# A change to a kernel

A Trainium2 kernel in raw Bass. Each change is traced through the code before it is run; then its result is given, and at the end why.

## The inputs

From the reference program:

~~~python
D_MODEL = 1024
BATCH = 1
SEQ = 512
DEPTH = 1
N_MEM = 256
GDN_HEADS = 8
GDN_DK = 128
GDN_DV = 128
GDN_KW = GDN_HEADS * GDN_DK
GDN_VW = GDN_HEADS * GDN_DV
SHORT_CONV = 4
CHUNK = 64
CONV_CH = D_MODEL
CONV_WIDTH = 31
XATTN_HEADS = 4
XATTN_HD = D_MODEL // XATTN_HEADS
D_FF = 2816
QKV_W = 2 * GDN_KW + GDN_VW
IN_SIZES = (QKV_W, GDN_VW, GDN_HEADS, GDN_HEADS, 2 * CONV_CH, 2 * D_MODEL)
IN_WIDTH = QKV_W + GDN_VW + 2 * GDN_HEADS + 2 * CONV_CH + 2 * D_MODEL
DN_ALPHA = (2 * DEPTH) ** 0.25
DN_BETA = (8 * DEPTH) ** -0.25
LN_EPS = 1e-5
RMS_EPS = 1e-6
_first_inputs = first_inputs
_narrow_inputs = first_inputs
D_MIX = 2 * D_MODEL
SSD_WIDTH = D_MIX // 2
SSD_HEAD_DIM = 64
SSD_HEADS = SSD_WIDTH // SSD_HEAD_DIM
SSD_GROUPS = 2
SSD_HPG = SSD_HEADS // SSD_GROUPS
SSD_STATE = 128
SSD_CONV = 5
SSD_CHUNK = 64
XBC_WIDTH = SSD_WIDTH + 2 * SSD_GROUPS * SSD_STATE
HG_WIDTH = D_MIX - SSD_WIDTH
HG_EXPAND = 128
HG_HEADS = HG_WIDTH // HG_EXPAND
HG_DK = HG_EXPAND
def setup_inputs(seed=0):
    out = dict(first_inputs(seed))
    for name, value in second_inputs(seed + 1).items():
        if name != "x":
            out[name + "_2"] = value
    for name, value in third_inputs(seed + 2).items():
        if name != "x":
            out[name + "_3"] = value
    return out
def setup_inputs(seed=0):
    import zlib
    import numpy as np
    out = dict(_drawn_inputs(seed))
    spreads = {}
    factors = {'d_skip_2': 62.518, 'e_sgu_ln_b_3': 2.696}
    for name, (base, spread) in spreads.items():
        noise = np.random.default_rng([zlib.crc32(name.encode()), seed]).standard_normal(out[name].shape)
        drawn = base * np.exp(spread * noise) if base else spread * noise
        out[name] = __import__('jax').numpy.asarray(drawn.astype(out[name].dtype))
    for name, factor in factors.items():
        out[name] = (out[name] * factor).astype(out[name].dtype)
    return out
~~~

## The kernel

This version passes the check below. Parts that the changes do not touch are left out, as marked.

~~~python
import math
from contextlib import ExitStack
from itertools import zip_longest
import concourse.bass as bass
from concourse import mybir
F32 = mybir.dt.float32
U32 = mybir.dt.uint32
ALU = mybir.AluOpType
ACT = mybir.ActivationFunctionType
AX = mybir.AxisListType.X
MUL, ADD, SUB, MAX, MIN = ALU.mult, ALU.add, ALU.subtract, ALU.max, ALU.min
TOK = 512
NT = 4
# ... lines 14 to 37 left out
        self.dry, self.at, self.count = True, {}, {}
# ... lines 39 to 44 left out
        self.at[step] = (sem, self.count[sem.name])
# ... lines 46 to 52 left out
class Engine:
    def __init__(self, name, eng, at):
        self.name, self.e, self.at, self.seen, self.latest = name, eng, at, {}, (None, 0)
# ... lines 56 to 65 left out
    def wait_ge(self, sem, value):
        if sem is not None and self.seen.get(sem.name, 0) < value:
            self.seen[sem.name] = value
            self.e.wait_ge(sem, value)
    def inc(self, sem, *step):
        self.at.add(sem, 1, step)
        self.latest = self.at.at[step]
        return sem
    def also(self, *step):
        self.at.at[step] = self.latest
    def fence(self, *step):
        self.at.at[("fence", self.name, *step)] = self.latest
class Turns:
# ... lines 79 to 81 left out
    def only(self, which):
        self.turn = tuple(which)
# ... lines 84 to 86 left out
    def take(self, *step, among=None):
        among = tuple(among or self.turn)
        i = self.i.get(among, 0)
        k, self.i[among] = among[i % len(among)], i + 1
        before = self.user.get(k)
        self.user[k], self.of[step] = step, k
        self.order.append((step, k, before))
        return k, before
class View:
    def __init__(self, ap):
        self.ap = ap
    def __call__(self, k):
        return self.ap[:, k, :]
# ... lines 100 to 104 left out
class Gemm:
    def __init__(self, name, W, c0, nf, nk, X, ready, tok=False, among=None):
        self.among = among
        self.name, self.W, self.c0, self.nf, self.nk, self.X, self.ready = name, W, c0, nf, nk, X, ready
        self.tok = tok
# ... lines 110 to 115 left out
def run(steps):
    for _ in steps:
        pass
def mixed(steps, aside, every):
    for k, _ in enumerate(steps):
# ... lines 121 to 125 left out
def assemble(nc, ctx, io, out):
    at = Marks()
    def sb(name, shape):
        return ctx.enter_context(nc.sbuf_tensor(name, shape, F32))
    sem = {}
    for stage in ("dense", "norm", "conv", "gdn", "mod", "xattn", "ssd", "hgrn", "even", "odd", "rwkv"):
        for q in ENGINES:
            sem[q, stage] = ctx.enter_context(nc.semaphore(f"{q}_{stage}"))
# ... lines 134 to 143 left out
    t512 = [t[:, 0:TOK] for t in T]
# ... lines 145 to 148 left out
    banks, weights = Turns(8), Turns(4)
    def mem(at_, tiles, width=TOK):
        return View(main[:, at_:at_ + tiles * width].rearrange("p (a b) -> p a b", b=width))
# ... lines 152 to 165 left out
    def bank(*step):
        return PS[banks.of.get(step, 0)]
# ... lines 168 to 171 left out
    def pe_pair(pe, g, j):
        s, m, n = sem["pe", "dense"], min(2, g.nf - j), g.X(0).shape[1]
        into = [banks.take(g.name, j + f, among=g.among) for f in range(m)]
        for kg in range(0, g.nk, 8):
            kk = min(8, g.nk - kg)
            slot, _ = weights.take(g, j, kg)
            wv = wbuf[slot][:, 0:kk * m * 128].rearrange("p (t n) -> p t n", t=kk)
            pe.wait_ge(*at("w", g.name, j, kg))
            for f in range(m):
                b, before = into[f]
                if kg == 0 and before:
                    pe.wait_ge(*at("out", *before))
                for k in range(kk):
                    pe.wait_ge(*at(*g.ready, kg + k))
                    i = pe.mm(PS[b][:, 0:n], wv[:, k, f * 128:(f + 1) * 128], g.X(kg + k),
                              start=kg + k == 0, stop=kg + k == g.nk - 1)
                    if k % 4 == 3 and k < kk - 1:
                        yield
                if kg + kk == g.nk:
                    i.then_inc(pe.inc(s, "mm", g.name, j + f), 1)
                else:
                    i.then_inc(pe.inc(s, "mm part", g.name, j + f, kg), 1)
                if f == m - 1:
                    pe.also("w used", g.name, j, kg)
                yield
    def out_pair(g, j, out_of):
        m, n = min(2, g.nf - j), g.X(0).shape[1]
# ... lines 199 to 205 left out
    def pe_gemm(pe, g):
        for j in range(0, g.nf, 2):
            yield from pe_pair(pe, g, j)
# ... lines 209 to 223 stand in the diff
                    pe.wait_ge(*at(*g.ready, k))
# ... lines 225 to 231 stand in the diff
                sp_input(sp, g)
                continue
            if before:
                sp.wait_ge(*at("w used", before[0].name, *before[1:]))
            if g.tok:
                src = g.W[0:g.nk * 128, g.c0 + j:g.c0 + j + kg]
                to = wbuf[slot][:, 0:g.nk * kg].rearrange("p (t n) -> p t n", t=g.nk)
            else:
                kk, m = min(8, g.nk - kg), min(2, g.nf - j)
                src = g.W[kg * 128:(kg + kk) * 128, g.c0 + j * 128:g.c0 + (j + m) * 128]
# ... lines 242 to 246 left out
    def pe_sum(pe, name, aps, ready, lhsT=None):
        b, before = banks.take(*name)
        if before:
            pe.wait_ge(*at("out", *before))
        for k, a in enumerate(aps):
            pe.wait_ge(*at(*ready[k]))
            i = pe.mm(PS[b][:, 0:a.shape[1]], ones if lhsT is None else lhsT, a, start=k == 0, stop=k == len(aps) - 1)
        i.then_inc(pe.inc(sem["pe", "norm"], "mm", *name), 1)
    def pe_squares(pe, name, nt):
        b, before = banks.take("squares", name)
        if before:
            pe.wait_ge(*at("out", *before))
        for k in range(nt):
            pe.wait_ge(*at("square", name, k))
            pe.mm(PS[b], ones, t512[1 + k % 3], start=k == 0, stop=k == nt - 1).then_inc(
                pe.inc(sem["pe", "norm"], "mm", "squares", name, k), 1)
    def dve_total(v, name, k, X, ready):
        v.wait_ge(*at(*ready, k))
        if k > 1:
            v.wait_ge(*at("total", name, k - 1))
        if k:
            v.tt(t512[5], t512[5] if k > 1 else X(0), X(k), ADD).then_inc(v.inc(sem["dve", "norm"], "total", name, k), 1)
    def dve_total_squares(v, name, k):
        v.wait_ge(*at("square", name, k))
        if k > 1:
            v.wait_ge(*at("square total", name, k - 1))
        if k:
            v.tt(t512[6], t512[6] if k > 1 else t512[1], t512[1 + k % 3], ADD).then_inc(
                v.inc(sem["dve", "norm"], "square total", name, k), 1)
# ... lines 276 to 287 stand in the diff
    def dve_rstd(v, name, out, scale, eps, nt):
        s = sem["dve", "norm"]
        v.wait_ge(*at("mm", "squares", name, nt - 1))
        v.ts(out, bank("squares", name), scale, eps, MUL, ADD).then_inc(v.inc(s, "out", "squares", name), 1)
# ... lines 292 to 294 left out
    def pe_ln(pe, name, X=None, ready=None, between=lambda pe: None):
        if X is None:
            pe_sum(pe, ("mean", name), [t512[5]], [("total", name, 7)])
        else:
            pe_sum(pe, ("mean", name), [X(k) for k in range(8)], [(*ready, k) for k in range(8)])
        between(pe)
        pe_squares(pe, name, 8)
    def act_ln(a, name, X, g, bias, func=ACT.Identity, between=lambda a: None, later=lambda a: None):
        s = sem["act", "norm"]
# ... lines 304 to 312 left out
    def dve_ln(v, name, X, ready, eps, between=lambda v: None):
        s = sem["dve", "norm"]
        v.wait_ge(*at("out", "mean", name))
        for k in range(8):
            v.wait_ge(*at(*ready, k))
# ... lines 318 to 323 left out
    def act_rms(a, name, X, ready, nt=8, out=None, bias=None, scale=None, total=False, rstd=t512[4]):
        act_squares(a, name, X, ready, nt, total)
        act_root(a, name, rstd)
        if bias is not None:
            for k in range(nt):
                a.wait_ge(*at("scaled", name, k))
                a.act(out(k), out(k), ACT.Identity, bias=bias(k), scale=scale(k)).then_inc(
                    a.inc(sem["act", "norm"], "rms", name, k), 1)
    def dve_rms(v, name, X, ready, out, scale=None, eps=1e-6, nt=8, rstd=t512[4]):
        s = sem["dve", "norm"]
        dve_rstd(v, name, rstd, 1.0 / (128 * nt), eps, nt)
        for k in range(nt):
            v.wait_ge(*at(*ready, k))
# ... lines 337 to 341 left out
    def pe_head_sums(pe, name, b, i, sq, ready):
        pe.wait_ge(*at(*ready))
        for c in range(NT):
            t = pe.mm(PS[b][:, 4 * i + c:4 * i + c + 1], sq[:, c * 128:(c + 1) * 128], ones[:, 0:1], start=True, stop=True)
        t.then_inc(pe.inc(sem["pe", "norm"], "mm", "head sums", name, i), 1)
    def dve_head_root(v, name, n, last, scale, eps):
        v.wait_ge(*at("mm", "head sums", name, last))
        v.ts(HR[:, 0:n], bank("head sums", name)[:, 0:n], scale, eps, MUL, ADD).then_inc(
            v.inc(sem["dve", "norm"], "out", "head sums", name), 1)
    def act_head_root(a, name, n):
        a.wait_ge(*at("out", "head sums", name))
        a.act(HR[:, 0:n], HR[:, 0:n], ACT.Sqrt).then_inc(a.inc(sem["act", "norm"], "head root", name), 1)
    def dve_head_rstd(v, name, n):
        v.wait_ge(*at("head root", name))
        v.recip(HR[:, 0:n], HR[:, 0:n]).then_inc(v.inc(sem["dve", "norm"], "head rstd", name), 1)
    def pe_head_spread(pe, name, i):
        b, before = banks.take("head", name, i)
# ... lines 359 to 364 left out
        t.then_inc(pe.inc(sem["pe", "norm"], "mm", "head", name, i), 1)
# ... lines 366 to 378 left out
    X = mem(0, 8)
# ... lines 380 to 385 left out
    def pe_ffn(pe, name, n, ready, aside=()):
# ... lines 387 to 401 left out
    def dve_ffn(v, name, ready, total, aside=iter(())):
# ... lines 403 to 412 left out
    def dve_residual(v, name, ready, total):
        for f in range(8):
            v.wait_ge(*at(*ready, f))
# ... lines 416 to 423 left out
    def pe_inverse(pe, s, name, x, MT, Dm, DT, fwd, n=4):
        h, halves, one = inv_parts(fwd)
        def transposed(step, src, ready):
# ... lines 427 to 429 left out
            pe.wait_ge(*at(*ready))
# ... lines 431 to 466 left out
    def act_inverse(a, s, name, Dm, DT, n=4):
        yield
        a.wait_ge(*at("mm", "inv d", 1, *name))
        a.copy(Dm[:, 0:n * 128], bank("inv d", 1, *name)[:, 0:n * 128]).then_inc(
            a.inc(s, "out", "inv d", 1, *name), 1)
        yield
        for m in LEVELS[1:]:
            if m > 2:
                a.wait_ge(*at("mm", "inv t", m, *name))
                a.copy(DT[:, 0:n * 128], bank("inv t", m, *name)[:, 0:n * 128]).then_inc(
# ... lines 477 to 481 left out
    def start_inverse(v, s, name, MT, DT, fwd, n=4):
        v.tt(c3(DT), c3(MT), mid(const(("a" if fwd else "b") + "1"), n), MUL).then_inc(v.inc(s, "inv first", *name), 1)
        v.wait_ge(*at("inv first", *name))
# ... lines 485 to 533 left out
    G_ab = Gemm("ab", w_in, 4096, 0, 8, X, x1, tok=True)
# ... lines 535 to 558 left out
        b, before = banks.take("mod")
# ... lines 560 to 574 left out
    def pe_mixers(pe):
        for j in range(0, 8, 2):
            run(pe_pair(pe, G_gate, j))
            run(pe_pair(pe, G_lin, j))
        b, before = banks.take("head sums", "qk", among=(0,))
        banks.only(range(1, 8))
        if before:
            pe.wait_ge(*at("out", *before))
        for f in range(8):
            run(pe_gemm(pe, G_qkv[f]))
            if f % 2:
                run(pe_gemm(pe, G_gc[f // 2]))
            if f > 1:
                for q in range(3 * f - 6, min(16, 3 * f - 3)):
# ... lines 589 to 595 stand in the diff
        for i in range(8, 16):
            pe_head_spread(pe, "qk", i)
        pe_gdn(pe)
        b, before = banks.take("head sums", "o1")
        if before:
            pe.wait_ge(*at("out", *before))
        for i in range(8):
            pe_head_sums(pe, "o1", b, i, t512[i], ("o square", i))
        for j in range(0, 8, 2):
            run(pe_pair(pe, G_z, j))
            for i in (j, j + 1):
                pe_head_spread(pe, "o1", i)
        run(pe_gemm(pe, G_ga))
# ... lines 609 to 611 left out
    def act_mixers(a):
# ... lines 613 to 619 left out
        for f in range(8):
            for i in range(3):
# ... lines 622 to 627 left out
                a.copy(src[:, 3:515], bank(f"qkv{f}", i)).then_inc(a.inc(s, "out", f"qkv{f}", i), 1)
                a.wait_ge(*at("conv4", q))
                a.act(Q(q), t512[q % 4], ACT.Silu).then_inc(a.inc(s, "q", q), 1)
                if q < 16:
# ... lines 632 to 634 left out
                    a.act(t512[4 + q % 4], Q(q), ACT.Square).then_inc(a.inc(s, "qk square", q), 1)
# ... lines 636 to 641 left out
        def between(a):
            for t in range(NT):
                a.wait_ge(*at("mm", "ab", t, 0))
                a.copy(ab[:, t, :], bank("ab", t, 0)[:, 0:16]).then_inc(a.inc(s, "out", "ab", t, 0), 1)
# ... lines 646 to 654 left out
        for i in range(8):
            for c in range(NT):
                a.wait_ge(*at("o done", c, i // 4))
            a.act(t512[i], O1(i), ACT.Square).then_inc(a.inc(s, "o square", i), 1)
# ... lines 659 to 754 left out
        b, before = banks.take("gdn e", c)
# ... lines 756 to 783 left out
        for _ in zip(*[pe_inverse(pe, s, ("gdn", c, i), g_x[i], four(MT1, i), four(Dm1, i), four(DT, i), True)
                       for i in range(2)]):
# ... lines 786 to 803 left out
        for _ in range(8):
            yield
        for _ in zip(*[act_inverse(a, s, ("gdn", c, i), four(Dm1, i), four(DT, i)) for i in range(2)]):
# ... lines 807 to 818 left out
        for _ in range(7):
# ... lines 820 to 853 left out
        for _ in zip(*[dve_inverse(v, s, ("gdn", c, i), g_x[i], four(Dm1, i), four(DT, i), True) for i in range(2)]):
# ... lines 855 to 905 left out
    def act_gdn_steps(a, c):
        s = sem["act", "gdn"]
        ts_ = slice(c * 128, (c + 1) * 128)
        for half in range(2):
# ... lines 910 to 913 left out
            a.copy(vn_at.ap[:, hs, :], c3(bank("gdn vn", c, half))).then_inc(a.inc(s, "out", "gdn vn", c, half), 1)
            yield
            a.wait_ge(*at("mm", "gdn o", c, half))
            a.copy(O1.ap[:, hs, ts_], c3(bank("gdn o", c, half))).then_inc(a.inc(s, "out", "gdn o", c, half), 1)
# ... lines 918 to 971 left out
        def out(f, b):
            v.wait_ge(*at("out", f"gc{f // 2}", f % 2))
            v.wait_ge(*at("mm", "conv out", f))
            v.stt(YC(f), b, par("b_conv_out", f), GC(f), ADD, MUL).then_inc(
                v.inc(sem["dve", "conv"], "out", "conv out", f), 1)
# ... lines 977 to 979 left out
    M = mem(25840, 8, 256)
# ... lines 981 to 985 left out
    G_xv = Gemm("xv", io["w_xkv"], 1024, 0, 8, M, ("memory",), tok=True)
    G_xq = Gemm("xq", io["w_xq"], 0, 8, 8, X, ("ln", "ln2"))
    G_xo = Gemm("xo", io["w_xo"], 0, 8, 8, O2, ("out", "xo in"))
    def pe_xattn_first(pe):
        input_here("mem")
        for j in (0, 2):
            run(pe_pair(pe, G_xk, j))
    def act_xattn_keys(a, fs):
        after(a, "mix")
        for f in fs:
            a.wait_ge(*at("mm", "xk", f))
            a.copy(KT(f), bank("xk", f)[:, 0:256]).then_inc(a.inc(sem["act", "xattn"], "out", "xk", f), 1)
    def pe_xattn(pe):
# ... lines 999 to 1005 stand in the diff
                b, before = banks.take("scores", t, g)
                if before:
# ... lines 1008 to 1038 left out
    def act_xattn(a):
        s = sem["act", "xattn"]
        act_xattn_keys(a, range(4, 8))
        for j in range(0, 1024, 256):
            for t in range(2):
                a.wait_ge(*at("mm", "xv", t, j))
                a.copy(VM.ap[:, t, j:j + 256], bank("xv", t, j)[:, 0:256]).then_inc(a.inc(s, "out", "xv", t, j), 1)
        for f in range(8):
            a.wait_ge(*at("mm", "xq", f))
            a.copy(QT(f), bank("xq", f)).then_inc(a.inc(s, "out", "xq", f), 1)
# ... lines 1049 to 1057 left out
        for f in range(8):
            a.wait_ge(*at("mm", "probs", f))
            a.copy(PT(f), bank("probs", f)).then_inc(a.inc(s, "out", "probs", f), 1)
        for f in range(8):
            a.wait_ge(*at("mm", "xo in", f))
            a.copy(O2(f), bank("xo in", f)).then_inc(a.inc(s, "out", "xo in", f), 1)
# ... lines 1064 to 1082 left out
    w_in2 = io["w_in_2"]
    H = mem(4352, 8)
    h2 = ("rms", "b2 in")
    Y2 = mem(8448, 16)
# ... lines 1087 to 1103 left out
    def act_block2(a):
# ... lines 1105 to 1110 left out
        act_rms(a, "b2 mlp", X, ("out", "out2 1"), out=H, bias=lambda k: mcol(24 + k), scale=lambda k: mcol(56 + k),
                total=True)
# ... lines 1113 to 1120 left out
    def dve_block2(v):
# ... lines 1122 to 1134 left out
        for i in range(2):
# ... lines 1136 to 1139 left out
            for f in range(8):
# ... lines 1141 to 1144 left out
                if i and f:
                    dve_total_squares(v, "b2 final", f - 1)
        dve_total_squares(v, "b2 final", 7)
# ... lines 1148 to 1150 left out
    SM = mem(33856, 1, 512)
    s4 = lambda o, n: SM.ap[:, 0, o:o + 4 * n].rearrange("p (t n) -> p t n", t=4)
    s_raw, s_dt, s_la, s_tmp = s4(0, 16), [s4(64, 16), s4(128, 16)], [s4(192, 16), s4(256, 16)], s4(320, 16)
# ... lines 1154 to 1164 stand in the diff
    v64 = lambda a: a.rearrange("p (h e) -> p h e", e=64)
    conv5 = lambda f: (XM, f) if f < 8 else (BC, f - 8)
    def ssd_order(d):
# ... lines 1168 to 1177 stand in the diff
            for g in range(3):
                b, before = banks.take("ssd tp", c, g)
                if before:
                    pe.wait_ge(*at("out", *before))
                for i in range(4 if g < 2 else 2):
                    V, k = (XM, 4 * g + i) if g < 2 else (BC, i)
                    pe.wait_ge(*at("xbc", 4 * g + i))
# ... lines 1185 to 1195 stand in the diff
                pe.wait_ge(*at("log a", d))
                for i, lhs in enumerate((incl, rest, "ones")):
                    t = pe.mm(PS[b][:, 16 * i:16 * i + 16], const(lhs), s_la[d][:, c, :], start=True, stop=True)
# ... lines 1199 to 1201 left out
                    pe.wait_ge(*at("out", *before))
                for g in range(2):
                    pe.wait_ge(*at("xbc", 8 + g))
# ... lines 1205 to 1216 stand in the diff
                    if before:
                        pe.wait_ge(*at("out", *before))
                    pe.wait_ge(*at("ssd xd", d, c))
                    for i in range(8):
                        h = 8 * g + i
                        pe.wait_ge(*at("ssd wd", d, c, h // 4))
                        t = pe.mm(PS[b][:, i * 64:(i + 1) * 64], W(h), XD.ap[:, 0, h * 64:(h + 1) * 64], start=True, stop=True)
# ... lines 1224 to 1230 left out
                    if n < NT - 1:
                        b, before = banks.take("ssd ds", d, c, g)
                        if before:
                            pe.wait_ge(*at("out", *before))
# ... lines 1235 to 1243 stand in the diff
            for c in range(NT):
# ... lines 1245 to 1251 stand in the diff
        after(a, "ffn2")
        for f in range(12):
            src = pad5[f % 4]
# ... lines 1255 to 1258 left out
            a.copy(src[:, 2:514], bank("xbc", f)).then_inc(a.inc(s, "out", "xbc", f), 1)
# ... lines 1260 to 1262 left out
        for t in range(NT):
            a.wait_ge(*at("mm", "dt", t, 0))
            a.copy(s_raw[:, t, :], bank("dt", t, 0)[:, 0:16]).then_inc(a.inc(s, "out", "dt", t, 0), 1)
# ... lines 1266 to 1271 left out
        for c in range(NT):
            for g in range(3):
                a.wait_ge(*at("mm", "ssd tp", c, g))
                if g < 2:
                    t = a.copy(XT.ap[:, c, g * 512:(g + 1) * 512], bank("ssd tp", c, g))
                else:
                    t = a.copy(BT.ap[:, c, :], bank("ssd tp", c, g)[:, 0:256])
# ... lines 1279 to 1301 stand in the diff
        s = sem["dve", "ssd"]
        for i in range(4):
            v.fill(pad5[i][:, 0:2], 0.0).then_inc(v.inc(s, "pad5", i), 1)
# ... lines 1305 to 1322 left out
        for c in range(NT):
# ... lines 1324 to 1326 left out
            for g in range(2):
                v.also("ssd yt", c, g)
        v.fence("ssd tp")
        after(v, "ssd tp")
# ... lines 1331 to 1340 stand in the diff
                    v.inc(s, "out", "ssd sc", d, c), 1)
                v.wait_ge(*at("out", "ssd sc", d, c))
                for q in range(4):
                    hs = slice(4 * q, 4 * q + 4)
                    v.wait_ge(*at("out", "ssd w", d, c, q))
                    v.tt(W.ap[:, hs, :], W.ap[:, hs, :], mid(SC.ap[:, q // 2, :], 4), MUL).then_inc(
                        v.inc(s, "ssd wd", d, c, q), 1)
                v.tt(v64(XD(0)), v64(XT(c)), bc(s_dt[d][:, c, :], 64), MUL).then_inc(v.inc(s, "ssd xd", d, c), 1)
                v.wait_ge(*at("ssd xd", d, c))
                v.wait_ge(*at("out", "ssd e", d, c))
                v.tt(v64(XD(1)), v64(XD(0)), bc(er, 64), MUL).then_inc(v.inc(s, "ssd xe", d, c), 1)
                for g in range(2):
# ... lines 1353 to 1365 left out
                    if n < NT - 1:
# ... lines 1367 to 1377 left out
                        v.also("out", "ssd ds", d, c, g)
                v.fence("ssd", d, n)
        for f in range(8):
            v.wait_ge(*at("out", "z2", f))
# ... lines 1382 to 1406 stand in the diff
    HALF = [slice(0, 64), slice(64, 128)]
    def hg_pairs(n, ap):
        a = ap.rearrange("p (j k s) -> p j k s", k=2, s=1 << n)
        return a[:, :, 0, :], a[:, :, 1, :]
    def hg_rounds(e, prepare, levels, chain, fill):
        run(prepare(e, 0))
        for i in range(8):
            behind = chain(e, i - 1) if i else iter(())
            ahead = prepare(e, i + 1) if i < 7 else iter(())
            more = fill(e, i)
            for _ in levels(e, i):
                next(behind, None)
                next(ahead, None)
# ... lines 1420 to 1428 left out
        def out(f, b):
            hs = slice(512 * (f % 2), 512 * (f % 2) + 512)
            o = 8 * d + f
            K, F = HK[g][:, hs], HE[0][:, hs]
            a.wait_ge(*at("mm", G_hf[d].name, f))
            if i > 1:
                a.wait_ge(*at("mm", "hg kt", i - 2))
            a.act(K, b, ACT.Sigmoid, scale=-1.0).then_inc(a.inc(s, "hg sigmoid k", i, f), 1)
            if i:
                a.wait_ge(*at("hg e", i - 1, 1))
                a.wait_ge(*at("hg k", i - 1, 1))
            a.act(F, b, ACT.Sigmoid).then_inc(a.inc(s, "out", G_hf[d].name, f), 1)
            a.wait_ge(*at("hg bounds"))
            a.wait_ge(*at("hg sigmoid k", i, f))
            a.act(K, K, ACT.Copy, scale=hcol(32, o)).then_inc(a.inc(s, "hg k0", i, f % 2), 1)
            a.wait_ge(*at("out", G_hf[d].name, f))
            a.act(F, F, ACT.Identity, bias=hcol(16, o), scale=hcol(32, o)).then_inc(a.inc(s, "hg f", i, f % 2), 1)
        yield from out_pair(G_hf[d], h, out)
    def dve_hg_prepare(v, i):
        s, h, g = sem["dve", "hgrn"], 2 * (i % 4), i % 2
        for _ in range(6):
            yield
        v.wait_ge(*at("out", "hq", h + 1))
# ... lines 1452 to 1454 left out
        v.tt(HQE[g], HQ.ap[:, h:h + 2, :].rearrange("p a b -> p (a b)"), HE[0], MUL).then_inc(v.inc(s, "hg q", i, 0), 1)
    def pe_hg_blocks(pe, i, n, K, Q):
        b, before = banks.take("hg level", i, n)
# ... lines 1458 to 1464 left out
    def pe_hg_levels(pe, i):
        s, h, d, g = sem["pe", "hgrn"], 2 * (i % 4), i // 4, i % 2
        K, Q = HK[g], HQE[g]
        for hd in range(2):
            pe.wait_ge(*at("hg k0", i, hd))
            pe.wait_ge(*at("out", "hq", h + hd))
# ... lines 1471 to 1479 left out
        b, before = banks.take("hg level", i, 6)
# ... lines 1481 to 1490 left out
        for b, before in two:
# ... lines 1492 to 1494 left out
        for hd in range(2):
# ... lines 1496 to 1501 left out
    def dve_hg_levels(v, i):
        s, d, g = sem["dve", "hgrn"], i // 4, i % 2
        K, Q = HK[g], HQE[g]
        for n in range(7):
# ... lines 1506 to 1520 left out
            if n == 0:
# ... lines 1522 to 1525 left out
                v.pick(AD[g].ap, hm(5, d), PS[banks.of.get(("hg level", i, "own"), 0)].rearrange("p (a b) -> p a b", b=64)).then_inc(
                    v.inc(s, "out", "hg level", i, "own"), 1)
            if n < 5:
                v.wait_ge(*at("out", "hg level", i, n - 1 if n else "own"))
                v.pick(AD[g].ap, hm(n, d), bank("hg level", i, n).rearrange("p (a b) -> p a b", b=64)).then_inc(
# ... lines 1531 to 1534 left out
    def act_hg_levels(a, i):
# ... lines 1536 to 1541 left out
        for k in range(2):
            ps, fs = slice(64 * k + 32 * d, 64 * k + 32 * d + 32), slice(32 - 32 * d, 64 - 32 * d)
            a.copy(AD[g].ap[ps, :, fs], b[ps, :, fs]).then_inc(a.inc(s, "out", "hg level", i, 5), 1)
# ... lines 1545 to 1549 left out
        for k in range(2):
            a.copy(AF[g].ap[HALF[k], :, HALF[k]], AD[g].ap[HALF[k], :, :]).then_inc(a.inc(s, "hg a", i, k), 1)
        a.wait_ge(*at("mm", "hg level", i, 6))
        a.copy(AF[g].ap[HALF[d], :, HALF[1 - d]],
# ... lines 1554 to 1556 left out
        for hd in range(2):
# ... lines 1558 to 1560 left out
            a.copy(KTR[:, 512 * hd:512 * hd + 512], bank("hg kt", i, hd)).then_inc(a.inc(s, "out", "hg kt", i, hd), 1)
        yield
        yield
    def pe_hg_chain(pe, i):
# ... lines 1565 to 1571 stand in the diff
                b, before = banks.take("hg ds", i, n)
                if before:
                    pe.wait_ge(*at("out", *before))
                for hd in range(2):
                    pe.wait_ge(*at("out", "hg kt", i, hd))
                    t = pe.mm(PS[b][:, 128 * hd:128 * hd + 128], KTR[:, tok(hd, c)], vs(hd, c), start=True, stop=True)
# ... lines 1578 to 1596 left out
        b, before = banks.take("hg sums", i)
        if before:
            pe.wait_ge(*at("out", *before))
        for hd in range(2):
            pe.wait_ge(*at("hg square", h + hd))
# ... lines 1602 to 1606 left out
    def act_hg_chain(a, i):
# ... lines 1608 to 1611 left out
        if d == 0:
            for hd in range(2):
                a.wait_ge(*at("mm", "hg o", i, hd))
                a.copy(Y2(8 + h + hd), bank("hg o", i, hd)).then_inc(a.inc(s, "out", "hg o", i, hd), 1)
# ... lines 1616 to 1619 left out
        for hd in range(2):
            a.wait_ge(*at("out", "hg o", i, hd))
            a.act(t512[hd], Y2(8 + h + hd), ACT.Square).then_inc(a.inc(s, "hg square", h + hd), 1)
        yield
    def dve_hg_chain(v, i):
# ... lines 1625 to 1653 left out
        v.ts(HGR(i - 4), bank("hg sums", i)[:, 0:8], 1.0 / 128, 1e-6, MUL, ADD).then_inc(v.inc(s, "out", "hg sums", i), 1)
        yield
    def pe_hg_fill(pe, i):
        for _ in range(4):
            yield
        if i % 2:
            yield from pe_pair(pe, G_out2[0], i - 1)
    def act_hg_fill(a, i):
        yield
    def dve_hg_fill(v, i):
        for _ in range(4):
            yield
        if i % 2:
            yield from out_pair(G_out2[0], i - 1, lambda f, b: dve_out2(v, 0, f, b))
    def dve_out2(v, k, f, b):
        v.wait_ge(*at("out", "mod"))
        v.wait_ge(*at("mm", f"out2 {k}", f))
        if k:
# ... lines 1672 to 1679 stand in the diff
        for j in range(0, 8, 2):
            run(pe_pair(pe, G_hg, j))
            for h in (j, j + 1):
# ... lines 1683 to 1686 left out
                for c in range(NT):
                    k = 4 * (h % 2) + c
                    t = pe.mm(PS[b][:, c * 128:(c + 1) * 128],
                              HGR.ap[:, h // 2, k:k + 1].broadcast_to([128, 128]), ident, start=True, stop=True)
                t.then_inc(pe.inc(sem["pe", "hgrn"], "mm", "hg rstd all", h), 1)
    def act_hgrn(a):
        s = sem["act", "hgrn"]
# ... lines 1694 to 1706 stand in the diff
        for f in range(8):
            a.wait_ge(*at("mm", "hg gate", f))
            if f < 2:
                a.wait_ge(*at("mm", "hg sums", 7))
            a.act(t512[f], bank("hg gate", f), ACT.Silu).then_inc(a.inc(s, "out", "hg gate", f), 1)
    def pool_hgrn(p):
        s = sem["pool", "hgrn"]
        after(p, "ssd")
        for k in range(2):
            if k:
                p.wait_ge(*at("hg masks"))
            for n in range(6):
                for d in range(2):
                    src = ident if n == 5 else const(("a" if d == 0 else "b") + str(1 << n))
                    p.move(HM.ap[HALF[k], n, HALF[d]], src[HALF[k], HALF[k]]).then_inc(p.inc(s, "hg masks"), 1)
        p.wait_ge(*at("hg masks"))
        for i in (0, 1, 4, 5):
# ... lines 1724 to 1726 left out
            p.fill(AD[i % 2].ap, 0.0).then_inc(p.inc(s, "hg ad zero", i), 1)
            p.fill(AF[i % 2].ap, 0.0).then_inc(p.inc(s, "hg a zero", i), 1)
    def dve_hgrn(v):
# ... lines 1730 to 1732 left out
        v.tt(HB[:, 0:16], raw, raw, SUB).then_inc(v.inc(s, "hg bounds", 0), 1)
        v.wait_ge(*at("hg bounds", 1))
        v.recip(HB[:, 16:32], HB[:, 0:16]).then_inc(v.inc(s, "hg bounds", 2), 1)
        v.wait_ge(*at("hg bounds", 2))
        v.tt(HB[:, 0:16], HB[:, 0:16], HB[:, 16:32], MUL).then_inc(v.inc(s, "hg bounds", 3), 1)
        v.wait_ge(*at("hg bounds", 3))
        v.tt(HB[:, 0:16], HB[:, 0:16], HB[:, 0:16], SUB).then_inc(v.inc(s, "hg bounds", 4), 1)
        v.wait_ge(*at("hg bounds", 4))
        v.ts(HB[:, 16:32], HB[:, 0:16], 1e-30, None, MAX).then_inc(v.inc(s, "hg bounds", 5), 1)
        v.ts(HB[:, 32:48], HB[:, 0:16], -1.0, 1.0, MUL, ADD).then_inc(v.inc(s, "hg bounds"), 1)
        hg_rounds(v, dve_hg_prepare, dve_hg_levels, dve_hg_chain, dve_hg_fill)
        v.wait_ge(*at("hg root"))
        v.recip(HGR.ap, HGR.ap).then_inc(v.inc(s, "hg rstd"), 1)
        for h in range(8):
            v.wait_ge(*at("mm", "hg rstd all", h))
            v.stt(Y2(8 + h), Y2(8 + h), par("hg_norm_w_2"), bank("hg rstd all", h), MUL, MUL).then_inc(
# ... lines 1749 to 1751 left out
            v.tt(Y2(8 + h), Y2(8 + h), t512[h], MUL).then_inc(v.inc(s, "y2 half", 1, h), 1)
# ... lines 1753 to 1789 left out
    def act_even(a):
        s = sem["act", "even"]
        act_rms(a, "even", X, x3)
        for f in range(8):
            a.wait_ge(*at("mm", "even v", f))
            a.copy(V3(f), bank("even v", f)).then_inc(a.inc(s, "out", "even v", f), 1)
        act_ln(a, "sgu", V3, "e_sgu_ln_g_3", "e_sgu_ln_b_3")
        for j in range(0, 8, 2):
            for f in (j, j + 1):
# ... lines 1799 to 1802 left out
                a.copy(pad3[j // 2 % 2].ap[:, f % 2, 1:513], bank("even x", f)).then_inc(
# ... lines 1804 to 1809 left out
        for f in range(8):
            a.wait_ge(*at("mm", "sgu tp", f))
            a.copy(t512[f], bank("sgu tp", f)).then_inc(a.inc(s, "out", "sgu tp", f), 1)
# ... lines 1813 to 1908 left out
    def act_odd(a):
        s = sem["act", "odd"]
        act_rms(a, "odd", X, x4, total=True, rstd=t512[7])
        for f in range(25):
            a.wait_ge(*at("mm", "p", f))
            a.copy(PP.ap[:, f, 1:513], bank("p", f)).then_inc(a.inc(s, "out", "p", f), 1)
        a.fence("p")
        act_rwkv(a)
        for f in range(4):
            a.wait_ge(*at("mm", "f", f))
            a.copy(F4(f), bank("f", f)).then_inc(a.inc(s, "out", "f", f), 1)
# ... lines 1920 to 1922 left out
        for g in range(4):
            for c in range(NT):
# ... lines 1925 to 1927 left out
                a.copy(U4(c), bank("dft d", g, c)[:, 0:256]).then_inc(a.inc(s, "out", "dft d", g, c), 1)
            a.wait_ge(*at("y4", g))
            a.wait_ge(*at("mm", "dft s", g))
            a.copy(t512[g], bank("dft s", g)).then_inc(a.inc(s, "out", "dft s", g), 1)
            a.wait_ge(*at("mm", "fnet", g))
            a.copy(YF(g), bank("fnet", g)).then_inc(a.inc(s, "out", "fnet", g), 1)
# ... lines 1934 to 1938 left out
    def dve_odd(v):
# ... lines 1940 to 1946 left out
        for k in range(8):
            v.stt(H3(k), X(k), par("o_norm_g_3", k), t512[7], MUL, MUL).then_inc(
                v.inc(sem["dve", "norm"], "rms", "odd 2", k), 1)
# ... lines 1950 to 1997 left out
    def pe_rw_head_sums(pe, name, x, ready):
        b, before = banks.take(*name)
        if before:
            pe.wait_ge(*at("out", *before))
        pe.wait_ge(*at(*ready))
# ... lines 2003 to 2006 left out
        b, before = banks.take(*name)
# ... lines 2008 to 2032 left out
    def pe_rw_products(pe, i):
        s, ft, d = sem["pe", "rwkv"], i // 2, i % 2
        FM, VK, MS = FMs[i % 3], VKs[i % 3], MSs[i % 6]
        cs = slice(ft * 128, (ft + 1) * 128)
        two = [banks.take(name, i) for name in ("rw w", "rw a")]
        for b, before in two:
# ... lines 2039 to 2042 left out
        for (b, _), name, r in zip(two, ("rw w", "rw a"), H2):
            pe.mm(PS[b], LW.ap[r, d, cs], TW.ap[r, d, :], start=True, stop=True).then_inc(pe.inc(s, "mm", name, i), 1)
        for _ in range(7):
# ... lines 2046 to 2050 left out
        for _ in range(5):
# ... lines 2052 to 2055 left out
        for k, (src, ready) in enumerate(((t_v, ("rw v", i)), (FM(2), ("rw f3", i)), (FM(3), ("rw f4", i)))):
# ... lines 2057 to 2082 left out
        for name, kind in (("rw rhs own", 1), ("rw y own", 2)):
# ... lines 2084 to 2088 left out
            for c in range(NT):
                s_ = slice(c * 128, (c + 1) * 128)
                for hd in range(2):
                    vs = VK(0)[:, c * 128 + 64 * hd:c * 128 + 64 * hd + 64]
# ... lines 2093 to 2099 left out
    def act_rw_products(a, i):
        s, ft, d = sem["act", "rwkv"], i // 2, i % 2
        FM, VK = FMs[i % 3], VKs[i % 3]
        s1, s2, s3, _ = r_sm[i % 4]
# ... lines 2104 to 2132 left out
        a.act(t_kk, t_k, ACT.Square, scale=par("o_k_k_3", ft)).then_inc(a.inc(s, "rw kk square", i), 1)
# ... lines 2134 to 2283 left out
    def pe_rw_chain(pe, i):
        s, ft, d = sem["pe", "rwkv"], i // 2, i % 2
        FM, VK, MS, DT, RP = FMs[i % 3], VKs[i % 3], MSs[i % 6], DTs[i % 3], RPs[i % 3]
        yb, before_y = banks.take("rw y", i, among=(0,))
        for hd in range(2):
# ... lines 2289 to 2350 left out
    def dve_rw_chain(v, i):
        s, ft, d = sem["dve", "rwkv"], i // 2, i % 2
        bon, RP = bons[ft % 2], RPs[i % 3]
        s1, s2, s3, _ = r_sm[i % 4]
# ... lines 2355 to 2579 left out
def kernel(**inputs):
# ... lines 2581 to 2585 left out
    io = {k[3:]: nc.dram_tensor(k, v.shape, mybir.dt.from_np(v.dtype), kind="ExternalInput").ap()
# ... lines 2587 to 2591 left out
~~~

## The check

Each version is built for the chip and then run in the instruction-level simulator with its race detector on. The run must end, and the outputs must be finite and agree with the reference within bounds. A version can fail by a data race, a semaphore race, a deadlock, NaN or inf, wrong values, a read of memory that it has not written, or a refusal by the build. The simulator fills memory that was never written with NaN and refuses most reads of bytes that still belong to an earlier tile.

## Change 1, to the kernel above

~~~diff
--- before.py
+++ after.py
@@ -209,15 +209,15 @@
     def out_gemm(g, out_of):
         for j in range(0, g.nf, 2):
             yield from out_pair(g, j, out_of)
-    def pe_tok(pe, g, ncols):
+    def pe_tok(pe, g, first, ncols):
         s = sem["pe", "dense"]
-        for j in range(0, ncols, 256):
+        for j in range(first, ncols, 256):
             m = min(256, ncols - j)
             slot, _ = weights.take(g, j, m)
             wv = wbuf[slot][:, 0:g.nk * m].rearrange("p (t n) -> p t n", t=g.nk)
             pe.wait_ge(*at("w", g.name, j, m))
             for t in range(g.X.ap.shape[2] // 128):
-                b, before = banks.take(g.name, t, j)
+                b, before = banks.take(g.name, t, j, among=g.among)
                 if before:
                     pe.wait_ge(*at("out", *before))
                 for k in range(g.nk):
@@ -225,7 +225,9 @@
                     i = pe.mm(PS[b][:, 0:m], g.X.ap[:, k, t * 128:(t + 1) * 128], wv[:, k, :], start=k == 0,
                               stop=k == g.nk - 1)
                 i.then_inc(pe.inc(s, "mm", g.name, t, j), 1)
-            pe.also("w used", g.name, j, m)
+                if 128 * (t + 1) == g.X.ap.shape[2]:
+                    pe.also("w used", g.name, j, m)
+                yield
     def sp_weights(sp):
         for (g, j, kg), slot, before in weights.order:
             if isinstance(g, str):
@@ -276,12 +278,14 @@
     def pe_total_squares(pe, name):
         pe_sum(pe, ("squares", name), [t512[6]], [("square total", name, 7)])
         pe.also("mm", "squares", name, 7)
+    def act_square(a, name, X, ready, k, total):
+        a.wait_ge(*at(*ready, k))
+        if k >= 3:
+            a.wait_ge(*(at("square total", name, max(1, k - 3)) if total else at("mm", "squares", name, k - 3)))
+        a.act(t512[1 + k % 3], X(k), ACT.Square).then_inc(a.inc(sem["act", "norm"], "square", name, k), 1)
     def act_squares(a, name, X, ready, nt, total=False):
         for k in range(nt):
-            a.wait_ge(*at(*ready, k))
-            if k >= 3:
-                a.wait_ge(*(at("square total", name, max(1, k - 3)) if total else at("mm", "squares", name, k - 3)))
-            a.act(t512[1 + k % 3], X(k), ACT.Square).then_inc(a.inc(sem["act", "norm"], "square", name, k), 1)
+            act_square(a, name, X, ready, k, total)
     def act_root(a, name, out):
         a.wait_ge(*at("out", "squares", name))
         a.act(out, out, ACT.Sqrt).then_inc(a.inc(sem["act", "norm"], "root", name), 1)
@@ -589,7 +593,7 @@
                     pe_head_sums(pe, "qk", b, q, t512[4 + q % 4], ("qk square", q))
         banks.only(range(8))
         def between(pe):
-            pe_tok(pe, G_ab, 16)
+            run(pe_tok(pe, G_ab, 0, 16))
             for i in range(8):
                 pe_head_spread(pe, "qk", i)
         pe_ln(pe, "conv ln", Yc, ("conv31",), between)
@@ -999,7 +1003,7 @@
         s = sem["pe", "xattn"]
         for j in (4, 6):
             run(pe_pair(pe, G_xk, j))
-        pe_tok(pe, G_xv, 1024)
+        run(pe_tok(pe, G_xv, 0, 1024))
         run(pe_gemm(pe, G_xq))
         for t in range(NT):
             for g in range(2):
@@ -1154,11 +1158,10 @@
     s_an = SM.ap[:, 0, 384:416]
     XT, BT, YT = mem(17168, 4, 1024), mem(21264, 4, 256), mem(22288, 4, 1024)
     S2 = mem(26384, 2, 512)
-    s_sets = []
-    for _at in (27408, 10496):
-        s_sets.append((mem(_at, 16, 128), mem(_at + 2048, 16, 128), mem(_at + 4096, 2, 1024), mem(_at + 6144, 2, 128),
-                       mem(_at + 6400, 1, 48).ap[:, 0, :]))
-    Z2 = mem(27408, 8)
+    RG, W = mem(10496, 16, 128), mem(12544, 16, 128)
+    s_sets = [(mem(xd, 2, 1024), mem(16640 + 256 * i, 2, 128), mem(34368 + 48 * i, 1, 48).ap[:, 0, :])
+              for i, xd in enumerate((14592, 27408))]
+    Z2 = View(Y2.ap[:, 0:8, :])
     G_xbc = Gemm("xbc", w_in2, 1024, 12, 8, H, h2)
     G_dt = Gemm("dt", w_in2, 2560, 0, 8, H, h2, tok=True)
     G_z2 = Gemm("z2", w_in2, 0, 8, 8, H, h2)
@@ -1168,10 +1171,26 @@
         return list(range(NT)) if d == 0 else list(range(NT - 1, -1, -1))
     def ssd_masks(d):
         return (("le", "gt", "le"), ("ge", "lt", "ge"))[d]
+    def pe_ssd_fill(pe):
+        yield from pe_gemm(pe, G_hq)
+        yield from pe_tok(pe, G_hv, 0, 512)
+    def act_hv(a, j):
+        for t in range(NT):
+            a.wait_ge(*at("mm", "hv", t, j))
+            a.copy(HV[j // 512].ap[:, t, j % 512:j % 512 + 256], bank("hv", t, j)[:, 0:256]).then_inc(
+                a.inc(sem["act", "ssd"], "out", "hv", t, j), 1)
+            yield
+    def act_ssd_fill(a):
+        def out(f, b):
+            a.wait_ge(*at("mm", "hq", f))
+            a.copy(HQ(f), b).then_inc(a.inc(sem["act", "ssd"], "out", "hq", f), 1)
+        yield from out_gemm(G_hq, out)
+        for j in (0, 256):
+            yield from act_hv(a, j)
     def pe_ssd(pe):
         s = sem["pe", "ssd"]
         run(pe_gemm(pe, G_xbc))
-        pe_tok(pe, G_dt, 16)
+        run(pe_tok(pe, G_dt, 0, 16))
         pe.fence("ssd in")
         for c in range(NT):
             ts_ = slice(c * 128, (c + 1) * 128)
@@ -1185,11 +1204,13 @@
                     t = pe.tp(PS[b][:, i * 128:(i + 1) * 128], V.ap[:, k, ts_], ident)
                 t.then_inc(pe.inc(s, "mm", "ssd tp", c, g), 1)
         pe.fence("ssd tp")
+        banks.only(range(2, 8))
+        more = pe_ssd_fill(pe)
         for d in range(2):
             incl, rest, _ = ssd_masks(d)
             for n, c in enumerate(ssd_order(d)):
                 ts_ = slice(c * 128, (c + 1) * 128)
-                RG, W, XD, SC, Ex = s_sets[n % 2]
+                XD, SC, Ex = s_sets[n % 2]
                 b, before = banks.take("ssd e", d, c)
                 if before:
                     pe.wait_ge(*at("out", *before))
@@ -1205,12 +1226,14 @@
                     pe.wait_ge(*at("xbc", 10 + g))
                     t = pe.mm(PS[b][:, g * 128:(g + 1) * 128], BC.ap[:, g, ts_], BC.ap[:, 2 + g, ts_], start=True, stop=True)
                 t.then_inc(pe.inc(s, "mm", "ssd sc", d, c), 1)
+                next(more, None)
                 for q in range(4):
                     b, before = banks.take("ssd w", d, c, q)
                     if before:
                         pe.wait_ge(*at("out", *before))
                     pe.wait_ge(*at("ssd rg", d, c))
                     pe.mm(PS[b], const(rest), four(RG, q), start=True, stop=True).then_inc(pe.inc(s, "mm", "ssd w", d, c, q), 1)
+                next(more, None)
                 for g in range(2):
                     gs = slice(512 * g, 512 * g + 512)
                     b, before = banks.take("ssd y", d, c, g)
@@ -1235,9 +1258,14 @@
                         pe.wait_ge(*at("ssd xe", d, c))
                         pe.mm(PS[b], BT.ap[:, c, g * 128:(g + 1) * 128], XD.ap[:, 1, gs], start=True, stop=True).then_inc(
                             pe.inc(s, "mm", "ssd ds", d, c, g), 1)
+                    if g == 0:
+                        next(more, None)
                 pe.fence("ssd", d, n)
-        run(pe_gemm(pe, G_z2))
-        for f in range(8):
+        run(more)
+        banks.only(range(8))
+        for f in range(8):
+            if f % 2 == 0:
+                run(pe_pair(pe, G_z2, f))
             b, before = banks.take("ssd ytp", f)
             if before:
                 pe.wait_ge(*at("out", *before))
@@ -1245,7 +1273,8 @@
                 pe.wait_ge(*at("ssd yt", c, f // 4))
                 t = pe.tp(PS[b][:, c * 128:(c + 1) * 128], YT.ap[:, c, f * 128:(f + 1) * 128], ident)
             t.then_inc(pe.inc(s, "mm", "ssd ytp", f), 1)
-        pe_squares(pe, "ssd", 8)
+        run(pe_tok(pe, G_hv, 512, 1024))
+        pe_total_squares(pe, "ssd")
         pe.fence("ssd")
     def act_ssd(a):
         s = sem["act", "ssd"]
@@ -1279,23 +1308,34 @@
                 t.then_inc(a.inc(s, "out", "ssd tp", c, g), 1)
         a.fence("ssd tp")
         after(a, "ssd tp")
+        more = act_ssd_fill(a)
         for d in range(2):
             for n, c in enumerate(ssd_order(d)):
-                RG, W, XD, SC, Ex = s_sets[n % 2]
+                XD, SC, Ex = s_sets[n % 2]
                 if n > 1 or d:
                     after(a, "ssd", d if n > 1 else 0, (n - 2) % 4)
                 a.wait_ge(*at("mm", "ssd e", d, c))
                 a.act(Ex, bank("ssd e", d, c)[:, 0:48], ACT.Exp).then_inc(a.inc(s, "out", "ssd e", d, c), 1)
                 for q in range(4):
+                    if n or d:
+                        a.wait_ge(*at("mm", "ssd y", *(((d, ssd_order(d)[n - 1]) if n else (0, NT - 1)) + (q // 2,))))
                     a.wait_ge(*at("mm", "ssd w", d, c, q))
                     a.act(W.ap[:, 4 * q:4 * q + 4, :], c3(bank("ssd w", d, c, q)), ACT.Exp).then_inc(
                         a.inc(s, "out", "ssd w", d, c, q), 1)
+                for _ in range(3):
+                    next(more, None)
                 a.fence("ssd", d, n)
+        run(more)
         after(a, "ssd", 1, 3)
         for f in range(8):
             a.wait_ge(*at("mm", "z2", f))
             a.act(Z2(f), bank("z2", f), ACT.Silu).then_inc(a.inc(s, "out", "z2", f), 1)
-        act_squares(a, "ssd", Z2, ("z2 y",), 8)
+            if f > 1:
+                act_square(a, "ssd", Z2, ("z2 y",), f - 2, True)
+        for f in (6, 7):
+            act_square(a, "ssd", Z2, ("z2 y",), f, True)
+        for j in (512, 768):
+            run(act_hv(a, j))
         act_root(a, "ssd", t512[4])
         a.fence("ssd")
     def dve_ssd(v):
@@ -1331,10 +1371,12 @@
         for d in range(2):
             incl, rest, msk = ssd_masks(d)
             for n, c in enumerate(ssd_order(d)):
-                RG, W, XD, SC, Ex = s_sets[n % 2]
+                XD, SC, Ex = s_sets[n % 2]
                 if n > 1 or d:
                     after(v, "ssd", d if n > 1 else 0, (n - 2) % 4)
                 ec, er, ea = (Ex[:, 16 * i:16 * i + 16] for i in range(3))
+                if n or d:
+                    v.wait_ge(*at("mm", "ssd w", *((d, ssd_order(d)[n - 1]) if n else (0, NT - 1)), 3))
                 v.tt(RG.ap, bc(s_la[d][:, c, :], 128), mid(const(incl), 16), MUL).then_inc(v.inc(s, "ssd rg", d, c), 1)
                 v.wait_ge(*at("mm", "ssd sc", d, c))
                 v.tt(SC.ap, c3(bank("ssd sc", d, c)[:, 0:256]), mid(const(msk), 2), MUL).then_inc(
@@ -1382,25 +1424,28 @@
             v.wait_ge(*at("mm", "ssd ytp", f))
             v.tt(Z2(f), Z2(f), bank("ssd ytp", f), MUL).then_inc(v.inc(s, "out", "ssd ytp", f), 1)
             v.also("z2 y", f)
+            if f:
+                dve_total_squares(v, "ssd", f - 1)
+        dve_total_squares(v, "ssd", 7)
         after(v, "ssd", 1, 3)
         dve_rstd(v, "ssd", t512[4], 1.0 / 1024, 1e-6, 8)
         for k in range(8):
             v.stt(Y2(k), Z2(k), par("ssd_norm_w_2", k), t512[4], MUL, MUL).then_inc(v.inc(s, "y2 half", 0, k), 1)
         v.fence("ssd")
-    HB = mem(21264, 1, 96).ap[:, 0, :]
-    HV, HQ = mem(17168, 4, 1024), mem(21392, 8)
-    HK, HQE = [mem(25488 + 1024 * i, 1, 1024)(0) for i in range(2)], [mem(27536 + 1024 * i, 1, 1024)(0) for i in range(2)]
-    HE = [mem(31632 - (2048 >> n), 1, 1024 >> n)(0) for n in range(7)]
-    HEA = [mem(31616 + 8 * i, 1, 8)(0) for i in range(2)]
-    AD, AF = [mem(31632 + 512 * i, 8, 64) for i in range(2)], [mem(32656 + 1024 * i, 8, 128) for i in range(2)]
-    KTR = mem(34704, 1, 1024)(0)
-    HGR = mem(36496, 4, 8)
-    HM = mem(35728, 6, 128)
+    HB = mem(34464, 1, 96).ap[:, 0, :]
+    HV, HQ = [mem(34592, 4, 512), mem(27408, 4, 512)], mem(29456, 8)
+    HK, HQE = [mem(17168 + 1024 * i, 1, 1024)(0) for i in range(2)], [mem(19216 + 1024 * i, 1, 1024)(0) for i in range(2)]
+    HE = [mem(23312 - (2048 >> n), 1, 1024 >> n)(0) for n in range(7)]
+    HEA = [mem(23296 + 8 * i, 1, 8)(0) for i in range(2)]
+    AD, AF = [mem(23312 + 512 * i, 8, 64) for i in range(2)], [mem(24336 + 1024 * i, 8, 128) for i in range(2)]
+    KTR = mem(26384, 1, 1024)(0)
+    HGR = mem(34560, 4, 8)
+    HM = mem(33552, 6, 128)
     SR = [mem(16656 + 256 * i, 2, 128) for i in range(2)]
     hcol = lambda o, i: HB[:, o + i:o + i + 1]
     hm = lambda n, d: mid(HM.ap[:, n, 64 * d:64 * d + 64], 8).bitcast(U32)
-    G_hv = Gemm("hv", w_in2, 5648, 0, 8, H, h2, tok=True)
-    G_hq = Gemm("hq", w_in2, 2576, 8, 8, H, h2)
+    G_hv = Gemm("hv", w_in2, 5648, 0, 8, H, h2, tok=True, among=(0, 1))
+    G_hq = Gemm("hq", w_in2, 2576, 8, 8, H, h2, among=(0, 1))
     G_hf = [Gemm(f"hf{d}", w_in2, 3600 + 1024 * d, 8, 8, H, h2) for d in range(2)]
     G_hg = Gemm("hg gate", w_in2, 6672, 8, 8, H, h2)
     hg_order = lambda i: ssd_order(i // 4)
@@ -1565,7 +1610,7 @@
         s, h, d, g = sem["pe", "hgrn"], 2 * (i % 4), i // 4, i % 2
         two = [banks.take("hg o", i, hd, among=(hd,)) for hd in range(2)]
         tok = lambda hd, c: slice(512 * hd + 128 * c, 512 * hd + 128 * c + 128)
-        vs = lambda hd, c: HV.ap[:, c, (h + hd) * 128:(h + hd + 1) * 128]
+        vs = lambda hd, c: HV[h // 4].ap[:, c, (h + hd) % 4 * 128:(h + hd) % 4 * 128 + 128]
         for n, c in enumerate(hg_order(i)):
             pe.wait_ge(*at("out", "hv", c, h // 2 * 256))
             if n < NT - 1:
@@ -1672,8 +1717,6 @@
             v.wait_ge(*at("out", "out2 0", f))
         v.stt(X(f), b, mcol(16 + f), X(f), MUL, ADD).then_inc(v.inc(sem["dve", "dense"], "out", f"out2 {k}", f), 1)
     def pe_hgrn(pe):
-        pe_tok(pe, G_hv, 1024)
-        run(pe_gemm(pe, G_hq))
         banks.only(range(2, 8))
         hg_rounds(pe, pe_hg_prepare, pe_hg_levels, pe_hg_chain, pe_hg_fill)
         banks.only(range(8))
@@ -1694,13 +1737,6 @@
         after(a, "ssd")
         a.wait_ge(*at("hg bounds", 0))
         a.act(HB[:, 0:16], HB[:, 0:16], ACT.Exp).then_inc(a.inc(s, "hg bounds", 1), 1)
-        for j in range(0, 1024, 256):
-            for t in range(NT):
-                a.wait_ge(*at("mm", "hv", t, j))
-                a.copy(HV.ap[:, t, j:j + 256], bank("hv", t, j)[:, 0:256]).then_inc(a.inc(s, "out", "hv", t, j), 1)
-        for f in range(8):
-            a.wait_ge(*at("mm", "hq", f))
-            a.copy(HQ(f), bank("hq", f)).then_inc(a.inc(s, "out", "hq", f), 1)
         hg_rounds(a, act_hg_prepare, act_hg_levels, act_hg_chain, act_hg_fill)
         a.wait_ge(*at("out", "hg sums", 7))
         a.act(HGR.ap, HGR.ap, ACT.Sqrt).then_inc(a.inc(s, "hg root"), 1)
~~~

### Trace

1. The hunks in order.
- `pe_tok` gains `first`, passes `among=g.among`, marks "w used" at the last t, and yields per t.
- `act_square` is split out of `act_squares`.
- The ab and xv calls become `run(pe_tok(..., 0, n))`.
- Memory: one RG and one W; two sets of (XD, SC, Ex); Z2 moves onto Y2[0:8].
- `pe_ssd_fill`, `act_hv`, `act_ssd_fill` are new; hq and hv columns 0 to 511 run inside the chunk loop on banks 0 and 1, the loop keeping banks 2 to 7.
- After the loop: z2 pairs interleave with "ssd ytp", then hv 512 to 1023, then a total of squares through t512[6].
- ACT and DVE gain waits on W and RG, and the squares are interleaved.
- The HGRN buffers move, HV is two halves, and the hv/hq work leaves `pe_hgrn` and `act_hgrn`.

2. `pe_tok`. For hv first=0, ncols=512: j=0, 256, m=256, t=0..3. For (512, 1024): j=512, 768, m=256. For ab m=16; xv runs over 1024. `if 128 * (t + 1) == g.X.ap.shape[2]` holds at t=3 for width 512 and at t=1 for M (width 256). `also` takes `latest`, set by the `inc` one line above with no yield between, so SP's `at("w used", before[0].name, *before[1:])` finds (name, j, m). Other calls of `pe_tok` in omitted lines cannot be seen.

3. Memory, in columns of `main`. RG 10496–12544, W 12544–14592, XD0 14592–16640, SC 16640–17152, below XT at 17168. XD1 27408–29456. Ex 34368–34464, just past SM (33856–34368). HB 34464–34560, HGR 34560–34592, HV[0] 34592–36640, HV[1] 27408–29456, HQ 29456–33552, HM 33552–34320. HK 17168–19216, HQE to 21264, HE 21264–23296, HEA to 23312, AD to 24336, AF to 26384, KTR 26384–27408. The old top of the moved buffers was 36528 (HGR), so their growth is 112 columns. The width of `main` is in omitted lines; no total can be formed.

4. Which of these overlap while both live? HV[0] and HQ are written in the loop, after ACT's `after(a, "ssd tp")`. HQ lies in space that belonged to the old set 0 and meets neither XD1 nor SM. HV[1] shares XD1's bytes, and its copies come after `after(a, "ssd", 1, 3)`, which covers PE's last XD read. HM overlaps SM, but Pool writes it after `after(p, "ssd")`. HK through KTR cover XT, BT, YT and S2; PE's ytp reads of YT precede `pe.fence("ssd")`. DVE's opening lines in `dve_hgrn` are omitted, but its visible HB writes do not hit those bytes. XM and BC are placed in omitted lines; old set 1 already reused 10496–16944 in the same loop.

5. RG with one copy: is it overwritten under PE? Chunk n's `v.tt(RG.ap, ...)` waits for "mm ssd w" of the previous chunk, q=3. At d=1, n=0 that is (0, 3, 3), and order(0) ends at c=3. PE matmuls complete in program order, as the Trainium skill's TensorE page says, so q=3 covers q=0..2.

6. W with one copy: ACT writes quarter q after "mm ssd y" of the previous chunk, g=q//2. Heads 4q..4q+3 with q=0, 1 are 0..7, group 0, matching `h = 8 * g + i`. DVE's in-place product on W precedes those matmuls through "ssd wd". The increment itself is in an omitted line; the bank is taken as ("ssd y", d, c, g). XD, SC and Ex keep two copies and the n-2 fence.

7. Fill counting. A hq pair with nk=8 yields at k=3 and at the end for each f: 4 per pair, 16 in all; hv yields 8. That is 24, and 8 chunks × 3 `next` is 24. ACT makes 3 steps a chunk. The body of `out_pair` is omitted (seven lines); if it yields in step with `pe_pair`, hq f drains at steps 1, 3, ..., 15 and hv at 16..23. `hg_rounds` advances both sides in the same way, which fits but does not show it.

8. Does this block? First chunk: PE steps 0..2 compute hq0 and half of hq1; ACT copies hq0 after its W exponentials. Chunk 1: PE step 4 opens pair 2 and needs "out hq 0", done at ACT step 1. Step 6 (chunk 2) needs hq1, ACT step 3 (chunk 1). Middle: step 17 (chunk 5, after y of g=0) needs hq7, ACT step 15, which needs PE step 15, earlier in chunk 5. Last: step 21 (chunk 7) needs hv t=3, ACT step 19, chunk 6. ACT's fill comes after its W writes of the chunk, so the y matmuls before PE's third `next` are already fed. No cycle under that yield pattern. A one-yield-per-f `out_pair` would have ACT in chunk 0 waiting for hq2; that remains the main unseen risk.

9. PSUM. A half-done hq group sits in bank 0 or 1 while other groups open banks 2 to 7. The Trainium skill's PSUM page limits what `first_mm` clears to the one bank, so the open sum survives. The first users wait on the earlier owner through `at("out", *before)`, and `user` is shared among all turn sets.

10. Tail. PE issues z2 0, z2 1, ytp 0, ytp 1, z2 2 and so on over eight banks; z2 4 meets a bank freed by ACT's Silu, ytp 4 one freed by DVE. ACT: z2 0, 1, 2, square 0, z2 3, square 1. Square 0 needs "z2 y" 0, hence ytp 0, issued before z2 2. DVE at f=1 multiplies, then waits for square 0, which needs only z2 2. Square 3 waits for total 1, which has read t512[1]; square 4 waits for total 1, which read t512[2]; square 5 for total 2. Last: total 7 follows square 7, which waits for total 4. No ring.

11. hv 512..1023 next: PE's t=2 waits for ACT's copy of t=0, made after squares 6 and 7, which need only DVE. `act_root` comes after those copies, so `pe_total_squares` can obtain a bank. `pe.also("mm", "squares", name, 7)` gives `dve_rstd` its mark, and `bank("squares", "ssd")` is the step `pe_sum` took.

12. Z2 on Y2[0:8], 8448–12544, lies over RG. ACT's first Silu comes after `after(a, "ssd", 1, 3)`, which covers the last RG reader. The final `v.stt(Y2(k), Z2(k), ...)` is in place on one address, and the ACT squares reading those bytes finished before the total that rstd depends on.

13. HGRN readers: `vs` takes `HV[h // 4]`, column (h+hd)%4*128; h=6, hd=1 gives half 1, column 384, written by j=768 at 256..511. The wait "out hv", c, h//2*256 = 768 matches. "out hq" keeps its name under another semaphore. The removed copies and matmuls all reappear once. New operands are ordinary ACT copies from PSUM and DVE adds in SBUF.

14. Weighing: no printed line shows a fault. The riskiest new access is ACT's single-copy W write against PE's y matmuls of the previous chunk, closed by the added wait on "mm ssd y" for group q//2. Residual risk lies in the yields of `out_pair` (deadlock) and the width of `main`. The forecast is a pass.

Verdict before the run: it passes the check (chance of passing: 81 in 100).

### Result

The version passed the check. It also gave the right result on a Trainium2 chip.

## Why change 1 passed

A near version deadlocked:

~~~text
DeadlockException: Deadlock detected!
simulate(): machine quiescent with 32 timeline(s) still parked — deadlock:
  core 0 I-14979: parked on SemWait { wait: SyncWait { sync_type: semaphore, id: 100, ant_name: Some("pe_dense"), wait_mode: sem_ge_imm, wait_value: Some(301), wait_reg: None }, receive_overhead_ns: 8 }
  core 0 I-18939: parked on SemWait { wait: SyncWait { sync_type: semaphore, id: 105, ant_name: Some("act_norm"), wait_mode: sem_ge_imm, wait_value: Some(110), wait_reg: None }, receive_overhead_ns: 11 }
[cut]
~~~

From that version to this one:

~~~diff
--- before.py
+++ after.py
@@ -279,10 +279,12 @@
         pe_sum(pe, ("squares", name), [t512[6]], [("square total", name, 7)])
         pe.also("mm", "squares", name, 7)
+    def act_square(a, name, X, ready, k, total):
+        a.wait_ge(*at(*ready, k))
+        if k >= 3:
+            a.wait_ge(*(at("square total", name, max(1, k - 3)) if total else at("mm", "squares", name, k - 3)))
+        a.act(t512[1 + k % 3], X(k), ACT.Square).then_inc(a.inc(sem["act", "norm"], "square", name, k), 1)
     def act_squares(a, name, X, ready, nt, total=False):
         for k in range(nt):
-            a.wait_ge(*at(*ready, k))
-            if k >= 3:
-                a.wait_ge(*(at("square total", name, max(1, k - 3)) if total else at("mm", "squares", name, k - 3)))
-            a.act(t512[1 + k % 3], X(k), ACT.Square).then_inc(a.inc(sem["act", "norm"], "square", name, k), 1)
+            act_square(a, name, X, ready, k, total)
     def act_root(a, name, out):
         a.wait_ge(*at("out", "squares", name))
@@ -1329,7 +1331,10 @@
             a.wait_ge(*at("mm", "z2", f))
             a.act(Z2(f), bank("z2", f), ACT.Silu).then_inc(a.inc(s, "out", "z2", f), 1)
+            if f > 1:
+                act_square(a, "ssd", Z2, ("z2 y",), f - 2, True)
+        for f in (6, 7):
+            act_square(a, "ssd", Z2, ("z2 y",), f, True)
         for j in (512, 768):
             run(act_hv(a, j))
-        act_squares(a, "ssd", Z2, ("z2 y",), 8, total=True)
         act_root(a, "ssd", t512[4])
         a.fence("ssd")
~~~

It holds because ACT issues all its squares before it waits for the second half of hv. Here they are also interleaved with the Silus: `if f > 1:` issues `act_square(..., f - 2, True)`, so square 0 follows the Silu of z2 2. By the trace below, squares placed after all eight Silus but before `act_hv` would break the ring too. DVE's new `dve_total_squares(v, "ssd", f - 1)` at f = 1 waits for that square before it multiplies ytp 2.

The near version ran all eight Silus, then both `act_hv` rounds, then the squares. Traced in code:
- DVE frees ytp 0 and ytp 1, then waits for square 0.
- PE takes eight banks in turn (z2 0, z2 1, ytp 0, ytp 1, z2 2, z2 3, ytp 2, ytp 3), so ytp 6 reuses ytp 2's bank and waits for `at("out", *before)`, a DVE product.
- z2 6 and z2 7 are already issued, so ACT finishes its Silus and waits for "mm hv". PE issues that only after ytp 7.

So ACT waits on PE, PE on DVE, DVE on ACT.

The message fits. The wait on `pe_dense` (301) is likely ACT's on hv, and the wait on `act_norm` (110) likely DVE's on square 0. It names neither engine, and PE's wait is not in the printed part.

The rule comes from the code: each engine's stream is in order, and a bank is reused only after its last owner is drained. The version passed in the simulator and, as a separate result, on the chip.

The trace in hindsight. Steps 10 and 11 decided it: ACT's squares stand before its wait for hv, and hv is last.

Step 10 says square 0 "needs only z2 2"; it also needs "z2 y" 0, DVE's first product, as that step itself says earlier. Step 11 says squares 6 and 7 "need only DVE"; they also need the Silus of z2 6 and 7, and PE's ytp 6 and 7 behind the products. Neither changes the outcome.

Step 4 left a gap: the old set 1 ended at 16944, while SC now reaches 17152.

Steps 7 and 8 guessed at the left-out body of `out_pair`; steps 3 and 4 met the unprinted width of `main` and unprinted buffers. The pass settles that the fill does not deadlock, the space suffices and no race was detected.

To carry over. When one engine's loop gains a wait on another engine's later work while its own output frees PSUM banks, list each engine's issue order and check that the awaited work does not stand behind something that needs those banks.
